# A change to a kernel

A Trainium2 kernel in Tile for eight cores. Each change is traced through the code before it is run; then its result is given, and at the end why.

## The inputs

From the reference program:

~~~python
D_MODEL = 2048
BATCH = 1
SEQ = 256
DEPTH = 2
N_EVEN = (DEPTH + 1) // 2
N_ODD = DEPTH // 2
DN_ALPHA = (2.0 * DEPTH) ** 0.25
DN_BETA = (8.0 * DEPTH) ** -0.25
LN_EPS = 1e-5
CS_BLOCK = 128
POOL_WIDTH = D_MODEL // 2
POOL_WINDOWS = (2, 4, 8, 16)
POOL_GROUPS = len(POOL_WINDOWS)
POOL_GROUP_DIM = POOL_WIDTH // POOL_GROUPS
SB_HEADS = 8
SB_HEAD_DIM = (D_MODEL - POOL_WIDTH) // SB_HEADS
SB_WIDTH = SB_HEADS * SB_HEAD_DIM
SB_BLOCK = 128
EVEN_IN = POOL_WIDTH + 3 * SB_WIDTH
EVEN_MIX = POOL_WIDTH + SB_WIDTH
SGU_WIDTH = D_MODEL
SGU_GROUPS = 8
SGU_GROUP_DIM = SGU_WIDTH // SGU_GROUPS
SGU_CHUNK = 128
ODD_IN = 2 * SGU_WIDTH
FFN_DIM = 5632
N_EXPERTS = 8
TOP_K = 2
EXPERT_DIM = 1408
kernel_name = 'hybrid_pool_stickbreak_sgu_moe_deepnorm'
_first_inputs = setup_float32
_narrow_inputs = setup_float32
~~~

The reference program's inputs, by name, type and shape, before any split over the cores:

~~~text
x: bfloat16 [1, 256, 2048]
even_w_in: bfloat16 [1, 2048, 4096]
even_pool_w: bfloat16 [1, 4, 256, 256]
even_pool_scale: bfloat16 [1, 1024]
even_w_out: bfloat16 [1, 2048, 2048]
even_ln1_g: bfloat16 [1, 2048]
even_ln1_b: bfloat16 [1, 2048]
even_ffn_w_gu: bfloat16 [1, 2048, 11264]
even_ffn_w_down: bfloat16 [1, 5632, 2048]
even_ln2_g: bfloat16 [1, 2048]
even_ln2_b: bfloat16 [1, 2048]
odd_w_in: bfloat16 [1, 2048, 4096]
odd_sgu_ln_g: bfloat16 [1, 2048]
odd_sgu_ln_b: bfloat16 [1, 2048]
odd_sgu_w: bfloat16 [1, 8, 128, 128]
odd_sgu_b: bfloat16 [1, 8, 128]
odd_w_out: bfloat16 [1, 2048, 2048]
odd_ln1_g: bfloat16 [1, 2048]
odd_ln1_b: bfloat16 [1, 2048]
odd_router: bfloat16 [1, 2048, 8]
odd_moe_w_gu: bfloat16 [1, 8, 2048, 2816]
odd_moe_w_down: bfloat16 [1, 8, 1408, 2048]
odd_ln2_g: bfloat16 [1, 2048]
odd_ln2_b: bfloat16 [1, 2048]
~~~

## The kernel

This version passes the check below. Lines that stand in the diff are not repeated here, as marked.

~~~python
import math
import numpy as np
from concourse import mybir
# ... lines 4 to 9 stand in the diff
G8 = [list(range(8))]
ALPHA = 4.0 ** 0.25
EPS = 1e-5
NEG = -30000.0
A8 = ("core_a", "core_b", "hbm")
def input_shard_spec():
    return {
        "even_pool_w": (None, ("core_a", "core_b"), None, "hbm"),
        "even_pool_scale": (None, A8),
        "odd_sgu_ln_g": (None, A8),
        "odd_sgu_ln_b": (None, A8),
        "odd_sgu_w": (None, A8, None, None),
        "odd_sgu_b": (None, A8, None),
        "odd_moe_w_gu": (None, A8, None, None),
        "odd_moe_w_down": (None, A8, None, None),
    }
def _tables():
    import ml_dtypes
    bf = ml_dtypes.bfloat16
    s = np.arange(256)[:, None]
    t = np.arange(256)[None, :]
    band = np.zeros((8, 128, 2, 256), np.float32)
    for r in range(8):
        w = (2, 4, 8, 16)[r // 2]
        m = ((s <= t) & (s > t - w)) / np.minimum(t + 1, w) - (s == t)
        band[r] = m.reshape(2, 128, 256).transpose(1, 0, 2)
    ident = np.eye(128, dtype=np.float32)
    sel = (np.arange(128)[:, None] % 16 == np.arange(16)[None, :]).astype(np.float32)
    j = np.arange(128)[:, None]
    k = np.arange(128)[None, :]
    tri_ge = (j >= k).astype(np.float32)
    msk = np.zeros((128, 384), np.float32)
# ... lines 42 to 50 stand in the diff
    return band.astype(bf), cf, cb, oh
def kernel(tc, ins, outs):
    nc = tc.nc
    V, S, P, T = nc.vector, nc.scalar, nc.gpsimd, nc.tensor
    band_np, cf_np, cb_np, oh_np = _tables()
    band_d = nc.inline_tensor(band_np, "band")
    cf_d = nc.inline_tensor(cf_np, "cf")
    cb_d = nc.inline_tensor(cb_np, "cb")
    oh_d = nc.inline_tensor(oh_np, "oh")
    pid = nc.sync.partition_id()
    from contextlib import ExitStack
    es = ExitStack()
    cpool = es.enter_context(tc.sbuf_pool(name="const", bufs=1))
    wa = es.enter_context(tc.sbuf_pool(name="wa", bufs=16))
    wb = es.enter_context(tc.sbuf_pool(name="wb", bufs=11))
    ap_ = es.enter_context(tc.sbuf_pool(name="acts", bufs=1))
    pmm = es.enter_context(tc.psum_pool(name="pmm", bufs=2))
    pbig = es.enter_context(tc.psum_pool(name="pbig", bufs=4))
    psm = es.enter_context(tc.psum_pool(name="psm", bufs=2))
    def WA(name):
# ... lines 71 to 170 stand in the diff
        flip[0] ^= 1
        if flip[0]:
# ... lines 173 to 194 stand in the diff
        xr = ap_.tile([128, 16, 16], F32, name=f"xr{nm}{h}", tag=f"xr{h}")
        V.scalar_tensor_tensor(out=xr[:], in0=own, scalar=ALPHA, in1=px[:], op0=ALU.mult, op1=ALU.add)
        sq = ap_.tile([128, 16, 16], F32, name=f"sq{nm}{h}", tag=f"sq{h}")
        S.activation(sq[:], xr[:], ACT.Square)
        st = ap_.tile([128, 32], F32, name=f"st{nm}{h}", tag=f"st{h}")
        V.tensor_reduce(out=st[:, 0:16], in_=xr[:].rearrange("p c a -> p a c"), axis=AX.X, op=ALU.add)
# ... lines 201 to 222 stand in the diff
            pt = pbig.tile([128, 8, 128], BF, name=f"pt{h}{b}", tag="big")
# ... lines 224 to 407 stand in the diff
~~~

## The check

Each version is built for the chip and then run in the instruction-level simulator with its race detector on. The run must end, and the outputs must be finite and agree with the reference within bounds. A version can fail by a data race, a semaphore race, a deadlock, NaN or inf, wrong values, a read of memory that it has not written, or a refusal by the build. The simulator fills memory that was never written with NaN and refuses most reads of bytes that still belong to an earlier tile. Tile gives a tile its slot at its first write; tiles of one tag take their slots in the order in which the code first writes them, while other ready work may be reordered; a deadlock over slots is found when the kernel is built.

## Change 1, to the kernel above

~~~diff
--- before.py
+++ after.py
@@ -4,6 +4,7 @@
 import concourse.bass as bass
 BF = mybir.dt.bfloat16
 F32 = mybir.dt.float32
+I32 = mybir.dt.int32
 ACT = mybir.ActivationFunctionType
 ALU = mybir.AluOpType
 AX = mybir.AxisListType
@@ -42,9 +43,11 @@
     strict = np.where(j < k, 0.0, NEG)
     msk[:, 0:128] = strict
     msk[:, 256:384] = strict
-    cf = np.concatenate([tri_ge, np.ones((128, 128)), msk, np.full((128, 128), 1.0 / 2048)], 1).astype(np.float32)
+    cf = np.concatenate([tri_ge, np.ones((128, 128)), msk, np.full((128, 128), 1.0 / 2048),
+                         np.broadcast_to(np.arange(256), (128, 256))], 1).astype(np.float32)
     trile = (j <= k).astype(np.float32)
-    cb = np.concatenate([ident, sel, trile], 1).astype(bf)
+    trilt = (j < k).astype(np.float32)
+    cb = np.concatenate([ident, sel, trile, trilt, np.ones((128, 128))], 1).astype(bf)
     oh = np.zeros((8, 128, 8), np.float32)
     for r in range(8):
         oh[r, :, r] = 1.0
@@ -71,100 +74,107 @@
         return wa.tile([128, 2816], BF, name=name, tag="wa")
     def WB(name):
         return wb.tile([128, 2048], BF, name=name, tag="wb")
+    chain = []
+    DEPTH = 3
+    def wload(out, in_):
+        i = nc.sync.dma_start(out=out, in_=in_)
+        if len(chain) >= DEPTH:
+            tc.add_manual_dep(i.ins, chain[-DEPTH].ins.name,
+                              mybir.DependencyInfo(mybir.DependencyClass.Sync, mybir.DependencyReason.DATA),
+                              reason="pace")
+        chain.append(i)
+        return i
     x = ins["x"][0]
-    cb = cpool.tile([128, 272], BF, name="cb")
+    cb = cpool.tile([128, 528], BF, name="cb")
     nc.scalar.dma_start(out=cb[:], in_=cb_d[:, :])
-    ident, sel, trile = cb[:, 0:128], cb[:, 128:144], cb[:, 144:272]
+    ident, sel, trile, trilt, ones_b = cb[:, 0:128], cb[:, 128:144], cb[:, 144:272], cb[:, 272:400], cb[:, 400:528]
     xt0 = WB("xt0")
     xt1 = WB("xt1")
     nc.sync.dma_start(out=xt0[:], in_=x[0:128, :])
     nc.sync.dma_start(out=xt1[:], in_=x[128:256, :])
-    xo = WB("xo")
-    for h in range(2):
-        nc.sync.dma_start(out=xo[h * 16:(h + 1) * 16, :], in_=x[bass.ds(pid * 16 + h * 128, 16), :])
     win = ins["even_w_in"][0].rearrange("(c p) f -> p c f", p=128)
-    g256 = (pid >> 1) * 256
-    wpv, wqk = [], []
+    wqk = []
     for i in range(4):
-        tpv = WA(f"wpv{i}")
-        v = tpv[:, 0:1536].rearrange("p (c f) -> p c f", c=4)
-        nc.sync.dma_start(out=v[:, :, 0:256], in_=win[:, 4 * i:4 * i + 4, bass.ds(g256, 256)])
-        nc.sync.dma_start(out=v[:, :, 256:384], in_=win[:, 4 * i:4 * i + 4, bass.ds(pid * 128 + 3072, 128)])
-        wpv.append(v)
-        vq = tpv[:, 1536:2560].rearrange("p (c f) -> p c f", c=4)
-        nc.sync.dma_start(out=vq[:, :, 0:128], in_=win[:, 4 * i:4 * i + 4, bass.ds(pid * 128 + 1024, 128)])
-        nc.sync.dma_start(out=vq[:, :, 128:256], in_=win[:, 4 * i:4 * i + 4, bass.ds(pid * 128 + 2048, 128)])
-        wqk.append(vq)
-    cf = cpool.tile([128, 768], F32, name="cf")
-    nc.scalar.dma_start(out=cf[:], in_=cf_d[:, :])
-    tri_ge, ones, amask, meanm = cf[:, 0:128], cf[:, 128:256], cf[:, 256:640], cf[:, 640:768]
+        t = WB(f"wqk{i}")
+        v = t[:].rearrange("p (c f) -> p c f", c=4)
+        for s_ in range(3):
+            nc.sync.dma_start(out=v[:, :, s_ * 128:(s_ + 1) * 128], in_=win[:, 4 * i:4 * i + 4, bass.ds(pid * 128 + 1024 * (s_ + 1), 128)])
+        wqk.append(v)
+    cf = cpool.tile([128, 1024], F32, name="cf")
+    nc.sync.dma_start(out=cf[:], in_=cf_d[:, :])
+    tri_ge, ones, amask, meanm, iota = cf[:, 0:128], cf[:, 128:256], cf[:, 256:640], cf[:, 640:768], cf[:, 768:1024]
+    wp = []
+    for i in range(2):
+        t = WB(f"wp{i}")
+        v = t[:].rearrange("p (c f) -> p c f", c=8)
+        nc.sync.dma_start(out=v[:], in_=win[:, 8 * i:8 * i + 8, bass.ds((pid >> 1) * 256, 256)])
+        wp.append(v)
     band = cpool.tile([128, 2, 256], BF, name="band")
     nc.sync.dma_start(out=band[:], in_=band_d[bass.ds(pid, 1)].rearrange("a p h t -> (a p) h t"))
-    oh = cpool.tile([128, 8], F32, name="oh")
-    nc.sync.dma_start(out=oh[:], in_=oh_d[bass.ds(pid, 1)].rearrange("a p e -> (a p) e"))
     poolw = cpool.tile([128, 2, 128], BF, name="poolw")
-    nc.scalar.dma_start(out=poolw[:], in_=ins["even_pool_w"][0, 0].rearrange("(j p) d -> p j d", p=128))
-    def vec(name, n, src):
-        t = cpool.tile([128, n], BF, name=name + "b")
-        nc.scalar.dma_start(out=t[:], in_=src.rearrange("(c p) -> p c", p=128))
-        f = cpool.tile([128, n], F32, name=name)
-        P.tensor_copy(out=f[:], in_=t[:])
-        return f
-    pscale = vec("pscale", 1, ins["even_pool_scale"][0])
-    lng, lnb = {}, {}
-    for k in ("even_ln1", "even_ln2", "odd_ln1", "odd_ln2"):
-        lng[k] = vec(k + "g", 16, ins[k + "_g"][0])
-        lnb[k] = vec(k + "b", 16, ins[k + "_b"][0])
+    nc.sync.dma_start(out=poolw[:], in_=ins["even_pool_w"][0, 0].rearrange("(j p) d -> p j d", p=128))
+    vrow = cpool.tile([128, 128], BF, name="vrow")
+    prow = cpool.tile([16, 128], BF, name="prow")
+    lnk = ("even_ln1", "even_ln2", "odd_ln1", "odd_ln2")
+    for q, k in enumerate(lnk):
+        for e, sfx in enumerate("gb"):
+            nc.sync.dma_start(out=vrow[(2 * q + e) * 16:(2 * q + e + 1) * 16, :], in_=ins[f"{k}_{sfx}"][0].rearrange("(c p) -> c p", p=128))
+    nc.sync.dma_start(out=prow[0:1, :], in_=ins["even_pool_scale"][0:1, :])
     wo = [WB("wo0"), WB("wo1")]
-    nc.sync.dma_start(out=wo[0][:], in_=ins["even_w_out"][0, bass.ds(pid * 128, 128), :])
-    nc.sync.dma_start(out=wo[1][:], in_=ins["even_w_out"][0, bass.ds(pid * 128 + 1024, 128), :])
+    wload(wo[0][:], ins["even_w_out"][0, bass.ds(pid * 128, 128), :])
+    wload(wo[1][:], ins["even_w_out"][0, bass.ds(pid * 128 + 1024, 128), :])
+    xo = WB("xo")
+    for h in range(2):
+        nc.sync.dma_start(out=xo[h * 16:(h + 1) * 16, :], in_=x[bass.ds(pid * 16 + h * 128, 16), :])
     gusrc = ins["even_ffn_w_gu"][0].rearrange("(c p) f -> p c f", p=128)
     fgu = []
     for i in range(8):
         t = WA(f"fgu{i}")
         v = t[:].rearrange("p (c f) -> p c f", c=2)
-        nc.sync.dma_start(out=v[:, :, 0:704], in_=gusrc[:, 2 * i:2 * i + 2, bass.ds(pid * 704, 704)])
-        nc.sync.dma_start(out=v[:, :, 704:1408], in_=gusrc[:, 2 * i:2 * i + 2, bass.ds(pid * 704 + 5632, 704)])
+        for u in range(2):
+            wload(v[:, :, u * 704:(u + 1) * 704], gusrc[:, 2 * i:2 * i + 2, bass.ds(pid * 704 + u * 5632, 704)])
         fgu += [v[:, 0, :], v[:, 1, :]]
+    oh = cpool.tile([128, 8], F32, name="oh")
+    nc.sync.dma_start(out=oh[:], in_=oh_d[bass.ds(pid, 1)].rearrange("a p e -> (a p) e"))
+    rw = cpool.tile([128, 16, 8], BF, name="rw")
+    nc.sync.dma_start(out=rw[:], in_=ins["odd_router"][0].rearrange("(c p) e -> p c e", p=128))
+    sg = cpool.tile([128, 256], BF, name="sg")
+    sb_ = cpool.tile([128, 256], BF, name="sb_")
+    nc.sync.dma_start(out=sg[:], in_=ins["odd_sgu_ln_g"][0:1, :].broadcast_to([128, 256]))
+    nc.sync.dma_start(out=sb_[:], in_=ins["odd_sgu_ln_b"][0:1, :].broadcast_to([128, 256]))
+    sbs = cpool.tile([128, 128], BF, name="sbs")
+    nc.sync.dma_start(out=sbs[:], in_=ins["odd_sgu_b"][0, 0:1, :].broadcast_to([128, 128]))
+    sw = cpool.tile([128, 128], BF, name="sw")
+    nc.sync.dma_start(out=sw[:], in_=ins["odd_sgu_w"][0, 0])
     fd = []
     for j in range(6):
         t = WB(f"fd{j}")
         n = 128 if j < 5 else 64
         if n == 64:
             V.memset(t[64:128, :], 0.0)
-        nc.sync.dma_start(out=t[0:n, :], in_=ins["even_ffn_w_down"][0, bass.ds(pid * 704 + j * 128, n), :])
+        wload(t[0:n, :], ins["even_ffn_w_down"][0, bass.ds(pid * 704 + j * 128, n), :])
         fd.append(t)
     wou, wod = [], []
     osrc = ins["odd_w_in"][0].rearrange("(c p) f -> p c f", p=128)
     for i in range(4):
         t = WB(f"wodd{i}")
         v = t[:].rearrange("p (c f) -> p c f", c=4)
-        nc.sync.dma_start(out=v[:, :, 0:256], in_=osrc[:, 4 * i:4 * i + 4, bass.ds(pid * 256, 256)])
-        nc.sync.dma_start(out=v[:, :, 256:512], in_=osrc[:, 4 * i:4 * i + 4, bass.ds(pid * 256 + 2048, 256)])
+        for u in range(2):
+            wload(v[:, :, u * 256:(u + 1) * 256], osrc[:, 4 * i:4 * i + 4, bass.ds(pid * 256 + u * 2048, 256)])
         wou += [v[:, k, :] for k in range(4)]
     for j in range(2):
         t = WB(f"wodo{j}")
-        nc.sync.dma_start(out=t[:], in_=ins["odd_w_out"][0, bass.ds(pid * 256 + j * 128, 128), :])
+        wload(t[:], ins["odd_w_out"][0, bass.ds(pid * 256 + j * 128, 128), :])
         wod.append(t)
-    sg = cpool.tile([128, 256], BF, name="sg")
-    sb_ = cpool.tile([128, 256], BF, name="sb_")
-    nc.scalar.dma_start(out=sg[:], in_=ins["odd_sgu_ln_g"][0:1, :].broadcast_to([128, 256]))
-    nc.scalar.dma_start(out=sb_[:], in_=ins["odd_sgu_ln_b"][0:1, :].broadcast_to([128, 256]))
-    sbs = cpool.tile([128, 128], BF, name="sbs")
-    nc.scalar.dma_start(out=sbs[:], in_=ins["odd_sgu_b"][0, 0:1, :].broadcast_to([128, 128]))
-    sw = cpool.tile([128, 128], BF, name="sw")
-    nc.scalar.dma_start(out=sw[:], in_=ins["odd_sgu_w"][0, 0])
-    rw = cpool.tile([128, 16, 8], BF, name="rw")
-    nc.scalar.dma_start(out=rw[:], in_=ins["odd_router"][0].rearrange("(c p) e -> p c e", p=128))
     mgu = []
     for c in range(16):
         t = WA(f"mgu{c}")
-        nc.sync.dma_start(out=t[:], in_=ins["odd_moe_w_gu"][0, 0, c * 128:(c + 1) * 128, :])
+        wload(t[:], ins["odd_moe_w_gu"][0, 0, c * 128:(c + 1) * 128, :])
         mgu.append(t)
     md = []
     for j in range(11):
         t = WB(f"md{j}")
-        nc.sync.dma_start(out=t[:], in_=ins["odd_moe_w_down"][0, 0, j * 128:(j + 1) * 128, :])
+        wload(t[:], ins["odd_moe_w_down"][0, 0, j * 128:(j + 1) * 128, :])
         md.append(t)
     flip = [0]
     def evac(out, in_):
@@ -173,22 +183,28 @@
             V.tensor_copy(out=out, in_=in_)
         else:
             S.activation(out, in_, ACT.Copy)
-    mhalf = cpool.tile([128, 16], F32, name="mhalf")
-    V.memset(mhalf[:], -0.5)
+    epst = cpool.tile([128, 1], F32, name="epst")
+    V.memset(epst[:], EPS)
+    one1 = cpool.tile([1, 1], F32, name="one1")
+    V.memset(one1[:], 1.0)
+    junk = cpool.tile([1, 1], F32, name="junk")
+    def table(func, dep):
+        S.activation(junk[:], dep, func, bias=one1[:], scale=0.0)
+    def exchange(h, dst, src, **kw):
+        with tc.collective(replica_groups=G8, shared_outs=[dst], sems=1, stream=f"s{h}") as cc:
+            cc.remote_dma_broadcast_einops(dst, src, remote_sem=cc.sems[0], **kw)
+            cc.wait_inc(cc.sems[0], 16, acquire=[dst])
     def rs_half(h, part, recv):
-        with tc.collective(replica_groups=G8, shared_outs=[recv[:]], sems=1) as cc:
-            cc.remote_dma_broadcast_einops(recv[:], part[:], remote_sem=cc.sems[0],
-                                           rearrange="R (S a) f -> S (R a) f", sizes={"a": 16})
-            cc.wait_inc(cc.sems[0], 16, acquire=[recv[:]])
+        exchange(h, recv[:], part, rearrange="R (S a) f -> S (R a) f", sizes={"a": 16})
     def ag_half(h, dst, src):
-        with tc.collective(replica_groups=G8, shared_outs=[dst], sems=1) as cc:
-            cc.remote_dma_broadcast_einops(dst, src, remote_sem=cc.sems[0], repeat="R p f -> S p R f")
-            cc.wait_inc(cc.sems[0], 16, acquire=[dst])
+        exchange(h, dst, src, repeat="R p f -> S p R f")
     def bc_tok(ap):
         return ap.unsqueeze(1).broadcast_to([128, 16, 16])
     def bc_ch(ap):
         return ap.unsqueeze(2).broadcast_to([128, 16, 16])
-    def ln_half(h, recv, own, lnk, out_f32, out_bf, nm):
+    def ln_half(h, recv, own, lk, out_bf, out_f32, nm):
+        gk = vt[:, 32 * lk:32 * lk + 16]
+        bk = vt[:, 32 * lk + 16:32 * lk + 32]
         px = psm.tile([128, 16, 16], F32, name=f"px{nm}{h}", tag="sm")
         for c in range(16):
             T.matmul(px[:, c, :], lhsT=recv[:, c * 128:(c + 1) * 128], rhs=sel, start=True, stop=True)
@@ -201,22 +217,23 @@
         V.tensor_reduce(out=st[:, 16:32], in_=sq[:].rearrange("p c a -> p a c"), axis=AX.X, op=ALU.add)
         pst = psm.tile([128, 32], F32, name=f"pst{nm}{h}", tag="sm")
         T.matmul(pst[:], lhsT=meanm, rhs=st[:], start=True, stop=True)
-        m = ap_.tile([128, 32], F32, name=f"m{nm}{h}", tag=f"m{h}")
+        m = ap_.tile([128, 32], F32, name=f"m{nm}{h}", tag=f"mst{h}")
         V.tensor_copy(out=m[:], in_=pst[:])
         v2 = ap_.tile([128, 16], F32, name=f"v2{nm}{h}", tag=f"v2{h}")
         V.tensor_tensor(out=v2[:], in0=m[:, 0:16], in1=m[:, 0:16], op=ALU.mult)
         V.tensor_tensor(out=v2[:], in0=m[:, 16:32], in1=v2[:], op=ALU.subtract)
-        V.tensor_scalar(out=v2[:], in0=v2[:], scalar1=0.0, scalar2=EPS, op0=ALU.max, op1=ALU.add)
+        V.tensor_scalar(out=v2[:], in0=v2[:], scalar1=0.0, scalar2=None, op0=ALU.max)
         rstd = ap_.tile([128, 16], F32, name=f"rs{nm}{h}", tag=f"rs{h}")
-        P.tensor_tensor(out=rstd[:], in0=v2[:], in1=mhalf[:], op=ALU.pow)
+        S.activation(rstd[:], v2[:], ACT.Sqrt, bias=epst[:])
         V.tensor_tensor(out=xr[:], in0=xr[:], in1=bc_tok(m[:, 0:16]), op=ALU.subtract)
+        V.reciprocal(out=rstd[:], in_=rstd[:])
         V.tensor_tensor(out=xr[:], in0=xr[:], in1=bc_tok(rstd[:]), op=ALU.mult)
-        V.tensor_tensor(out=xr[:], in0=xr[:], in1=bc_ch(lng[lnk][:]), op=ALU.mult)
+        V.tensor_tensor(out=xr[:], in0=xr[:], in1=bc_ch(gk), op=ALU.mult)
+        V.tensor_tensor(out=out_bf, in0=xr[:], in1=bc_ch(bk), op=ALU.add)
         if out_f32 is not None:
-            V.tensor_tensor(out=out_f32, in0=xr[:], in1=bc_ch(lnb[lnk][:]), op=ALU.add)
-            S.activation(out_bf, out_f32, ACT.Copy)
-        else:
-            V.tensor_tensor(out=out_bf, in0=xr[:], in1=bc_ch(lnb[lnk][:]), op=ALU.add)
+            V.tensor_tensor(out=out_f32, in0=xr[:], in1=bc_ch(bk), op=ALU.add)
+        return rstd
+    table(ACT.Softplus, one1[:])
     xT = ap_.tile([128, 2, 16, 128], BF, name="xT", tag="xT")
     for h, xt in enumerate((xt0, xt1)):
         for b in range(2):
@@ -224,184 +241,291 @@
             for c in range(8):
                 T.transpose(pt[:, c, :], xt[:, (b * 8 + c) * 128:(b * 8 + c + 1) * 128], ident)
             evac(xT[:, h, b * 8:(b + 1) * 8, :], pt[:])
-    own = ap_.tile([128, 2, 16, 16], F32, name="own")
-    po = psm.tile([128, 16, 32], BF, name="po", tag="sm")
+    qk = ap_.tile([128, 2, 256], BF, name="qk", tag="u0")
+    pqs = [pmm.tile([128, 2, 128], F32, name=f"pq{j}", tag="mm") for j in range(2)]
+    pvs = [pbig.tile([128, 128], F32, name=f"pv{h}", tag="big") for h in range(2)]
     for c in range(16):
-        T.transpose(po[:, c, :], xo[0:32, c * 128:(c + 1) * 128], ident[0:32, 0:32])
-    for h in range(2):
-        V.tensor_copy(out=own[:, h], in_=po[:, :, h * 16:(h + 1) * 16])
-    qk = ap_.tile([128, 2, 256], BF, name="qk")
+        w = wqk[c // 4][:, c % 4, :]
+        for j in range(2):
+            T.matmul(pqs[j][:], lhsT=w[:, j * 128:(j + 1) * 128], rhs=xT[:, :, c, :], start=c == 0, stop=c == 15)
+        for h in range(2):
+            T.matmul(pvs[h][:], lhsT=xT[:, h, c, :], rhs=w[:, 256:384], start=c == 0, stop=c == 15)
     for j in range(2):
-        pq = pmm.tile([128, 2, 128], F32, name=f"pq{j}", tag="mm")
-        for c in range(16):
-            T.matmul(pq[:], lhsT=wqk[c // 4][:, c % 4, j * 128:(j + 1) * 128], rhs=xT[:, :, c, :], start=c == 0, stop=c == 15)
-        evac(qk[:, j, :], pq[:].rearrange("p h t -> p (h t)"))
-    pv = ap_.tile([128, 2, 384], BF, name="pv")
-    for h in range(2):
-        pp = pmm.tile([128, 384], F32, name=f"pp{h}", tag="mm")
-        for c in range(16):
-            T.matmul(pp[:], lhsT=xT[:, h, c, :], rhs=wpv[c // 4][:, c % 4, :], start=c == 0, stop=c == 15)
-        evac(pv[:, h, :], pp[:])
+        evac(qk[:, j, :], pqs[j][:].rearrange("p h t -> p (h t)"))
+    vv = ap_.tile([128, 2, 128], BF, name="vv", tag="x1")
+    for h in range(2):
+        evac(vv[:, h, :], pvs[h][:])
     zz = psm.tile([128, 384], F32, name="zz", tag="sm")
     T.matmul(zz[:, 0:256], lhsT=qk[:, 1, 0:128], rhs=qk[:, 0, :], start=True, stop=True)
     T.matmul(zz[:, 256:384], lhsT=qk[:, 1, 128:256], rhs=qk[:, 0, 128:256], start=True, stop=True)
-    zs = ap_.tile([128, 384], F32, name="zs")
+    zs = ap_.tile([128, 384], F32, name="zs", tag="g0")
     V.scalar_tensor_tensor(out=zs[:], in0=zz[:], scalar=1.0 / math.sqrt(128.0), in1=amask, op0=ALU.mult, op1=ALU.add)
-    sp = ap_.tile([128, 384], F32, name="sp")
+    sp = ap_.tile([128, 384], F32, name="sp", tag="g1")
     S.activation(sp[:], zs[:], ACT.Softplus)
+    table(ACT.Exp, zs[0:1, 0:1])
     ss = psm.tile([128, 384], F32, name="ss", tag="sm")
     T.matmul(ss[:, 256:384], lhsT=tri_ge, rhs=sp[:, 256:384], start=True, stop=True)
     T.matmul(ss[:, 0:128], lhsT=tri_ge, rhs=sp[:, 0:128], start=True, stop=True)
     T.matmul(ss[:, 128:256], lhsT=tri_ge, rhs=sp[:, 128:256], start=True, stop=False)
     T.matmul(ss[:, 128:256], lhsT=ones, rhs=sp[:, 256:384], start=False, stop=True)
     V.tensor_tensor(out=zs[:], in0=zs[:], in1=ss[:], op=ALU.subtract)
-    aa = ap_.tile([128, 384], BF, name="aa")
+    aa = ap_.tile([128, 384], BF, name="aa", tag="x0")
     S.activation(aa[:], zs[:], ACT.Exp)
-    mixT = ap_.tile([128, 2, 256], BF, name="mixT")
-    dT = ap_.tile([128, 2, 256], BF, name="dT")
+    pp = ap_.tile([128, 2, 256], BF, name="pp", tag="u1")
+    for h in range(2):
+        ppp = pbig.tile([128, 256], F32, name=f"ppp{h}", tag="big")
+        for c in range(16):
+            T.matmul(ppp[:], lhsT=xT[:, h, c, :], rhs=wp[c // 8][:, c % 8, :], start=c == 0, stop=c == 15)
+        evac(pp[:, h, :], ppp[:])
+    mixT = ap_.tile([128, 2, 256], BF, name="mixT", tag="m1")
+    dT = ap_.tile([128, 2, 256], BF, name="dT", tag="m0")
     pd = psm.tile([128, 2, 256], F32, name="pd", tag="sm")
     for j in range(2):
-        T.matmul(pd[:, j, 0:128], lhsT=pv[:, 0, j * 128:(j + 1) * 128], rhs=band[:, 0, 0:128], start=True, stop=True)
-        T.matmul(pd[:, j, 128:256], lhsT=pv[:, 0, j * 128:(j + 1) * 128], rhs=band[:, 0, 128:256], start=True, stop=False)
-        T.matmul(pd[:, j, 128:256], lhsT=pv[:, 1, j * 128:(j + 1) * 128], rhs=band[:, 1, 128:256], start=False, stop=True)
+        T.matmul(pd[:, j, 0:128], lhsT=pp[:, 0, j * 128:(j + 1) * 128], rhs=band[:, 0, 0:128], start=True, stop=True)
+        T.matmul(pd[:, j, 128:256], lhsT=pp[:, 0, j * 128:(j + 1) * 128], rhs=band[:, 0, 128:256], start=True, stop=False)
+        T.matmul(pd[:, j, 128:256], lhsT=pp[:, 1, j * 128:(j + 1) * 128], rhs=band[:, 1, 128:256], start=False, stop=True)
     V.tensor_copy(out=dT[:], in_=pd[:])
+    vt = cpool.tile([128, 129], F32, name="vt")
+    pvt = psm.tile([128, 130], BF, name="pvt", tag="sm")
+    T.transpose(pvt[:, 0:128], vrow[:], ident)
+    T.transpose(pvt[:, 128:129], prow[0:1, :], ident[0:1, 0:1])
+    V.tensor_copy(out=vt[:], in_=pvt[:, 0:129])
     py = pmm.tile([128, 256], F32, name="py", tag="mm")
     for j in range(2):
         T.matmul(py[:], lhsT=poolw[:, j, :], rhs=dT[:, j, :], start=j == 0, stop=j == 1)
-    V.tensor_scalar(out=mixT[:, 0, :], in0=py[:], scalar1=pscale[:], scalar2=None, op0=ALU.mult)
+    V.tensor_scalar(out=mixT[:, 0, :], in0=py[:], scalar1=vt[:, 128:129], scalar2=None, op0=ALU.mult)
     pov = pmm.tile([128, 256], F32, name="pov", tag="mm")
-    T.matmul(pov[:, 0:128], lhsT=pv[:, 0, 256:384], rhs=aa[:, 0:128], start=True, stop=True)
-    T.matmul(pov[:, 128:256], lhsT=pv[:, 0, 256:384], rhs=aa[:, 128:256], start=True, stop=False)
-    T.matmul(pov[:, 128:256], lhsT=pv[:, 1, 256:384], rhs=aa[:, 256:384], start=False, stop=True)
+    T.matmul(pov[:, 0:128], lhsT=vv[:, 0, :], rhs=aa[:, 0:128], start=True, stop=True)
+    T.matmul(pov[:, 128:256], lhsT=vv[:, 0, :], rhs=aa[:, 128:256], start=True, stop=False)
+    T.matmul(pov[:, 128:256], lhsT=vv[:, 1, :], rhs=aa[:, 256:384], start=False, stop=True)
     V.tensor_copy(out=mixT[:, 1, :], in_=pov[:])
-    def out_proj(h, lhs_list, rhs_list, nm, gate=None):
-        part = ap_.tile([128, 2048], BF, name=f"part{nm}{h}", tag=f"part{h}")
+    own = ap_.tile([128, 2, 16, 16], F32, name="own")
+    po = psm.tile([128, 16, 32], BF, name="po", tag="sm")
+    for c in range(16):
+        T.transpose(po[:, c, :], xo[0:32, c * 128:(c + 1) * 128], ident[0:32, 0:32])
+    for h in range(2):
+        V.tensor_copy(out=own[:, h], in_=po[:, :, h * 16:(h + 1) * 16])
+    def out_proj(h, lhs_list, rhs_list, nm):
+        part = ap_.tile([128, 2064], BF, name=f"part{nm}{h}", tag=f"part{h}")
         n = len(lhs_list)
         pb = [pbig.tile([128, 512], F32, name=f"pb{nm}{h}{q}", tag="big") for q in range(4)]
         for i in range(n):
             for q in range(4):
                 T.matmul(pb[q][:], lhsT=lhs_list[i], rhs=rhs_list[i][:, q * 512:(q + 1) * 512], start=i == 0, stop=i == n - 1)
         for q in range(4):
-            o = part[:, q * 512:(q + 1) * 512]
-            if gate is None:
-                evac(o, pb[q][:])
-            elif q % 2:
-                V.tensor_scalar(out=o, in0=pb[q][:], scalar1=gate, scalar2=None, op0=ALU.mult)
+            evac(part[:, q * 512:(q + 1) * 512], pb[q][:])
+        recv = ap_.tile([128, 2048], BF, name=f"recv{nm}{h}", tag=f"recv{h}")
+        rs_half(h, part[:, 0:2048], recv)
+        return recv
+    class Norm:
+        def __init__(self, nm, own_in, lk, tokmajor=False):
+            self.nm, self.own_in, self.lk, self.tm = nm, own_in, lk, tokmajor
+            self.own = ap_.tile([128, 2, 16, 16], F32, name=f"own{nm}", tag="ownB" if nm in ("a", "c") else "own")
+            self.obf = [ap_.tile([128, 16, 16], BF, name=f"obf{nm}{h}", tag=f"obf{h}") for h in range(2)]
+            if not tokmajor:
+                self.hall = [ap_.tile([128, 8, 16, 16], BF, name=f"hall{nm}{h}", tag=f"hall{h}") for h in range(2)]
             else:
-                S.activation(o, pb[q][:], ACT.Copy, scale=gate)
-        recv = ap_.tile([128, 2048], BF, name=f"recv{nm}{h}", tag=f"recv{h}")
-        rs_half(h, part, recv)
-        return recv
-    def norm_and_gather(recvs, own_in, lnk, nm, compact=False):
-        o = ap_.tile([128, 2, 16, 16], F32, name=f"own{nm}", tag="ownB" if nm in ("a", "c") else "own")
-        obf = ap_.tile([128, 2, 16, 16], BF, name=f"obf{nm}", tag="obf")
-        hall = ap_.tile([128, 2, 8, 16, 16], BF, name=f"hall{nm}", tag="hall")
-        for h in range(2):
-            ln_half(h, recvs[h], own_in[:, h], lnk, o[:, h], obf[:, h], nm)
-            ag_half(h, hall[:, h].rearrange("p r c a -> p r (c a)"), obf[:, h].rearrange("p c a -> p (c a)"))
-        if not compact:
-            return o, hall
-        hc = ap_.tile([128, 2, 16, 128], BF, name=f"hc{nm}", tag="xT")
-        for h in range(2):
-            V.tensor_copy(out=hc[:, h].rearrange("p c (r a) -> p c r a", a=16), in_=hall[:, h].rearrange("p r c a -> p c r a"))
-        return o, hall, hc
+                self.hall = [ap_.tile([128, 2064], BF, name=f"htm{nm}{h}", tag=f"hall{h}") for h in range(2)]
+        def run(self, h, recv, nxt):
+            table(ACT.Sqrt, recv[0:1, 0:1])
+            rstd = ln_half(h, recv, self.own_in[:, h], self.lk, self.obf[h][:], self.own[:, h], self.nm)
+            table(nxt, rstd[0:1, 0:1])
+            if not self.tm:
+                ag_half(h, self.hall[h][:].rearrange("p r c a -> p r (c a)"), self.obf[h][:].rearrange("p c a -> p (c a)"))
+            else:
+                tm = ap_.tile([16, 2064], BF, name=f"tmc{h}", tag=f"part{h}")
+                to_token_major(h, self.obf[h], tm, "c")
+                pl = psm.tile([16, 8], F32, name=f"pl{h}", tag="sm")
+                for c in range(16):
+                    T.matmul(pl[:], lhsT=self.obf[h][:, c, :], rhs=rw[:, c, :], start=c == 0, stop=c == 15)
+                V.tensor_copy(out=tm[:, 2048:2064].bitcast(F32), in_=pl[:])
+                exchange(h, self.hall[h][:].bitcast(F32), tm[:].bitcast(F32), repeat="R a f -> S (R a) f")
+    def to_token_major(h, src, tm, nm):
+        for b in range(2):
+            pf = psm.tile([16, 8, 128], BF, name=f"pf{nm}{h}{b}", tag="sm")
+            for c in range(8):
+                T.transpose(pf[:, c, :], src[:, b * 8 + c, :], ident)
+            evac(tm[:, b * 1024:(b + 1) * 1024], pf[:].rearrange("p c d -> p (c d)"))
     recvs = [out_proj(h, [mixT[:, j, h * 128:(h + 1) * 128] for j in range(2)], wo, "a") for h in range(2)]
-    own, hall = norm_and_gather(recvs, own, "even_ln1", "a")
+    na = Norm("a", own, 0)
+    for h in range(2):
+        na.run(h, recvs[h], ACT.Silu)
     actT = ap_.tile([128, 11, 256], BF, name="actT", tag="actT")
     V.memset(actT[64:128, 5, :], 0.0)
-    def gate_up(wlist, hall, nchunks, tail, F, nm):
-        for j in range(nchunks):
-            pg = pmm.tile([128, 2, 256], F32, name=f"pg{nm}{j}", tag="mm")
-            m = 128 if (j < nchunks - 1 or not tail) else tail
+    recvs = []
+    for h in range(2):
+        for j in range(6):
+            pg = pmm.tile([128, 2, 128], F32, name=f"pgf{h}{j}", tag="mm")
+            m = 128 if j < 5 else 64
             for u in range(2):
                 for c in range(16):
-                    T.matmul(pg[0:m, u, :], lhsT=wlist[c][:, u * F + j * 128:u * F + j * 128 + m],
-                             rhs=hall[:, :, :, c, :], start=c == 0, stop=c == 15)
-            sl = ap_.tile([128, 256], F32, name=f"sl{nm}{j}", tag=f"sl{j % 2}")
+                    T.matmul(pg[0:m, u, :], lhsT=fgu[c][:, u * 704 + j * 128:u * 704 + j * 128 + m],
+                             rhs=na.hall[h][:, :, c, :], start=c == 0, stop=c == 15)
+            sl = ap_.tile([128, 128], F32, name=f"slf{h}{j}", tag=f"slf{j % 2}")
             S.activation(sl[0:m, :], pg[0:m, 0, :], ACT.Silu)
-            V.tensor_tensor(out=actT[0:m, j, :], in0=sl[0:m, :], in1=pg[0:m, 1, :], op=ALU.mult)
-    gate_up(fgu, hall, 6, 64, 704, "f")
-    recvs = [out_proj(h, [actT[:, j, h * 128:(h + 1) * 128] for j in range(6)], fd, "b") for h in range(2)]
-    own, hall, hc = norm_and_gather(recvs, own, "even_ln2", "b", True)
+            V.tensor_tensor(out=actT[0:m, j, h * 128:(h + 1) * 128], in0=sl[0:m, :], in1=pg[0:m, 1, :], op=ALU.mult)
+        recvs.append(out_proj(h, [actT[:, j, h * 128:(h + 1) * 128] for j in range(6)], fd, "b"))
+    nb = Norm("b", na.own, 1)
+    for h in range(2):
+        nb.run(h, recvs[h], ACT.Gelu_apprx_tanh)
     pw = psm.tile([128, 128], BF, name="pw", tag="sm")
     T.transpose(pw[:], sw[:], ident)
     wT = ap_.tile([128, 128], BF, name="wT")
     V.tensor_tensor(out=wT[:], in0=pw[:], in1=trile, op=ALU.mult)
-    uT = ap_.tile([128, 2, 256], F32, name="uT")
-    vg = ap_.tile([128, 2, 256], F32, name="vg")
-    bst = ap_.tile([128, 12], F32, name="bst")
-    for h in range(2):
+    recvs = []
+    st1 = []
+    hcs = ap_.tile([128, 2, 16, 128], BF, name="hcs", tag="xT")
+    for h in range(2):
+        hc = hcs[:, h]
+        V.tensor_copy(out=hc.rearrange("p c (r a) -> p c r a", a=16), in_=nb.hall[h][:].rearrange("p r c a -> p c r a"))
         pvv = pmm.tile([128, 256], F32, name=f"pvv{h}", tag="mm")
         for c in range(16):
-            T.matmul(pvv[:], lhsT=hc[:, h, c, :], rhs=wou[c][:, 256:512], start=c == 0, stop=c == 15)
-        S.activation(vg[:, h, :], pvv[:], ACT.Gelu_apprx_tanh)
-        V.bn_stats(out=bst[:, h * 6:(h + 1) * 6], in_=vg[:, h, :])
-    ball = ap_.tile([128, 8, 12], F32, name="ball")
-    ag_half(0, ball[:], bst[:])
-    for j in range(2):
-        pu = pmm.tile([128, 256], F32, name=f"pu{j}", tag="mm")
-        for c in range(16):
-            T.matmul(pu[:], lhsT=wou[c][:, j * 128:(j + 1) * 128], rhs=hall[:, :, :, c, :], start=c == 0, stop=c == 15)
-        S.activation(uT[:, j, :], pu[:], ACT.Gelu_apprx_tanh)
-    mv = ap_.tile([128, 2, 2], F32, name="mv")
-    rst2 = ap_.tile([128, 2], F32, name="rst2")
-    vln = ap_.tile([128, 2, 256], BF, name="vln")
-    for h in range(2):
-        V.bn_aggr(out=mv[:, h, :], in_=ball[:, :, h * 6:(h + 1) * 6])
-    V.tensor_scalar(out=rst2[:], in0=mv[:, :, 1], scalar1=EPS, scalar2=None, op0=ALU.add)
-    P.tensor_tensor(out=rst2[:], in0=rst2[:], in1=mhalf[:, 0:2], op=ALU.pow)
-    for h in range(2):
-        V.tensor_scalar(out=vg[:, h, :], in0=vg[:, h, :], scalar1=mv[:, h, 0:1], scalar2=rst2[:, h:h + 1], op0=ALU.subtract, op1=ALU.mult)
-        V.tensor_tensor(out=vg[:, h, :], in0=vg[:, h, :], in1=sg[:], op=ALU.mult)
-        V.tensor_tensor(out=vln[:, h, :], in0=vg[:, h, :], in1=sb_[:], op=ALU.add)
-    mx = ap_.tile([128, 2, 256], BF, name="mx")
-    for j in range(2):
-        pm = psm.tile([128, 2, 128], F32, name=f"pm{j}", tag="sm")
-        for h in range(2):
-            T.matmul(pm[:, h, :], lhsT=vln[:, h, j * 128:(j + 1) * 128], rhs=wT[:], start=True, stop=True)
-        tmp = ap_.tile([128, 2, 128], F32, name=f"mt{j}", tag=f"mt{j}")
+            T.matmul(pvv[:], lhsT=hc[:, c, :], rhs=wou[c][:, 256:512], start=c == 0, stop=c == 15)
+        vg = ap_.tile([128, 256], F32, name=f"vg{h}", tag=f"g{h}")
+        S.activation(vg[:], pvv[:], ACT.Gelu_apprx_tanh)
+        bst = ap_.tile([128, 6], F32, name=f"bst{h}")
+        V.bn_stats(out=bst[:], in_=vg[:])
+        ball = ap_.tile([128, 8, 6], F32, name=f"ball{h}")
+        ag_half(h, ball[:], bst[:])
+        pu = pmm.tile([128, 2, 128], F32, name=f"pu{h}", tag="mm")
+        for j in range(2):
+            for c in range(16):
+                T.matmul(pu[:, j, :], lhsT=wou[c][:, j * 128:(j + 1) * 128], rhs=hc[:, c, :], start=c == 0, stop=c == 15)
+        uT = ap_.tile([128, 2, 128], F32, name=f"uT{h}", tag=f"u{h}")
+        S.activation(uT[:], pu[:], ACT.Gelu_apprx_tanh)
+        st1.append((vg, ball, uT))
+    for h in range(2):
+        vg, ball, uT = st1[h]
+        mv = ap_.tile([128, 2], F32, name=f"mv{h}")
+        V.bn_aggr(out=mv[:], in_=ball[:].rearrange("p r f -> p (r f)"))
+        rst2 = ap_.tile([128, 1], F32, name=f"rst2{h}")
+        S.activation(rst2[:], mv[:, 1:2], ACT.Sqrt, bias=epst[:])
+        V.reciprocal(out=rst2[:], in_=rst2[:])
+        V.tensor_scalar(out=vg[:], in0=vg[:], scalar1=mv[:, 0:1], scalar2=rst2[:], op0=ALU.subtract, op1=ALU.mult)
+        V.tensor_tensor(out=vg[:], in0=vg[:], in1=sg[:], op=ALU.mult)
+        vln = ap_.tile([128, 256], BF, name=f"vln{h}")
+        V.tensor_tensor(out=vln[:], in0=vg[:], in1=sb_[:], op=ALU.add)
+        pm = psm.tile([128, 2, 128], F32, name=f"pm{h}", tag="sm")
+        for j in range(2):
+            T.matmul(pm[:, j, :], lhsT=vln[:, j * 128:(j + 1) * 128], rhs=wT[:], start=True, stop=True)
+        tmp = ap_.tile([128, 2, 128], F32, name=f"mt{h}", tag=f"m{h}")
         V.tensor_tensor(out=tmp[:], in0=pm[:], in1=sbs[:].unsqueeze(1).broadcast_to([128, 2, 128]), op=ALU.add)
-        V.tensor_tensor(out=mx[:, j, :], in0=tmp[:].rearrange("p h t -> p (h t)"), in1=uT[:, j, :], op=ALU.mult)
-    recvs = [out_proj(h, [mx[:, j, h * 128:(h + 1) * 128] for j in range(2)], wod, "c") for h in range(2)]
-    own, hall, hc = norm_and_gather(recvs, own, "odd_ln1", "c", True)
+        mx = ap_.tile([128, 2, 128], BF, name=f"mx{h}", tag=f"x{h}")
+        V.tensor_tensor(out=mx[:], in0=tmp[:], in1=uT[:], op=ALU.mult)
+        recvs.append(out_proj(h, [mx[:, j, :] for j in range(2)], wod, "c"))
+    nn = Norm("c", nb.own, 2, tokmajor=True)
+    for h in range(2):
+        nn.run(h, recvs[h], ACT.Exp)
     gates = ap_.tile([128, 2], F32, name="gates")
-    for h in range(2):
-        pl = psm.tile([128, 8], F32, name=f"pl{h}", tag="sm")
-        for c in range(16):
-            T.matmul(pl[:], lhsT=hc[:, h, c, :], rhs=rw[:, c, :], start=c == 0, stop=c == 15)
-        lg = ap_.tile([128, 8], F32, name=f"lg{h}")
-        V.tensor_copy(out=lg[:], in_=pl[:])
+    mk = ap_.tile([128, 2], F32, name="mk")
+    mkb = ap_.tile([128, 2], BF, name="mkb")
+    for h in range(2):
+        lg = nn.hall[h][:, 2048:2064].bitcast(F32)
         mx8 = ap_.tile([128, 8], F32, name=f"mx8{h}")
-        V.max(out=mx8[:], in_=lg[:])
+        V.max(out=mx8[:], in_=lg)
         le = ap_.tile([128, 1], F32, name=f"le{h}")
         jk = ap_.tile([128, 8], F32, name=f"jk{h}")
-        V.tensor_tensor(out=jk[:], in0=lg[:], in1=oh[:], op=ALU.mult)
+        V.tensor_tensor(out=jk[:], in0=lg, in1=oh[:], op=ALU.mult)
         V.tensor_reduce(out=le[:], in_=jk[:], axis=AX.X, op=ALU.add)
+        V.tensor_scalar(out=mk[:, h:h + 1], in0=le[:], scalar1=mx8[:, 1:2], scalar2=None, op0=ALU.is_ge)
+        V.tensor_copy(out=mkb[:, h:h + 1], in_=mk[:, h:h + 1])
         e3 = ap_.tile([128, 2], F32, name=f"e3{h}")
         V.tensor_scalar(out=e3[:, 0:1], in0=mx8[:, 1:2], scalar1=mx8[:, 0:1], scalar2=None, op0=ALU.subtract)
         V.tensor_scalar(out=e3[:, 1:2], in0=le[:], scalar1=mx8[:, 0:1], scalar2=None, op0=ALU.subtract)
         S.activation(e3[:], e3[:], ACT.Exp)
         V.tensor_scalar(out=e3[:, 0:1], in0=e3[:, 0:1], scalar1=1.0, scalar2=None, op0=ALU.add)
         V.reciprocal(out=e3[:, 0:1], in_=e3[:, 0:1])
-        mk = ap_.tile([128, 1], F32, name=f"mk{h}")
-        V.tensor_scalar(out=mk[:], in0=le[:], scalar1=mx8[:, 1:2], scalar2=None, op0=ALU.is_ge)
-        V.tensor_tensor(out=mk[:], in0=mk[:], in1=e3[:, 0:1], op=ALU.mult)
-        V.tensor_tensor(out=gates[:, h:h + 1], in0=mk[:], in1=e3[:, 1:2], op=ALU.mult)
+        V.tensor_tensor(out=gates[:, h:h + 1], in0=e3[:, 1:2], in1=e3[:, 0:1], op=ALU.mult)
+    ppos = psm.tile([128, 4], F32, name="ppos", tag="sm")
+    T.matmul(ppos[:, 0:1], lhsT=trilt, rhs=mkb[:, 0:1], start=True, stop=True)
+    T.matmul(ppos[:, 1:2], lhsT=trilt, rhs=mkb[:, 1:2], start=True, stop=False)
+    T.matmul(ppos[:, 1:2], lhsT=ones_b, rhs=mkb[:, 0:1], start=False, stop=True)
+    T.matmul(ppos[:, 2:3], lhsT=ones_b, rhs=mkb[:, 0:1], start=True, stop=False)
+    T.matmul(ppos[:, 2:3], lhsT=ones_b, rhs=mkb[:, 1:2], start=False, stop=True)
+    pos = ap_.tile([128, 2], F32, name="pos")
+    V.tensor_copy(out=pos[:], in_=ppos[:, 0:2])
+    cnt_f = ap_.tile([1, 2], F32, name="cnt_f")
+    V.tensor_scalar(out=cnt_f[:, 0:1], in0=ppos[0:1, 2:3], scalar1=1.0, scalar2=None, op0=ALU.max)
+    V.tensor_scalar(out=cnt_f[:, 1:2], in0=ppos[0:1, 2:3], scalar1=128.5, scalar2=None, op0=ALU.is_ge)
+    V.tensor_scalar(out=cnt_f[:, 1:2], in0=cnt_f[:, 1:2], scalar1=511.0, scalar2=1.0, op0=ALU.mult, op1=ALU.add)
+    cnt = ap_.tile([1, 2], I32, name="cnt")
+    V.tensor_copy(out=cnt[:], in_=cnt_f[:])
+    regs = {}
+    for nm, eng in (("T", T), ("S", S), ("V", V)):
+        n = eng.value_load(cnt[0:1, 0:1], min_val=1, max_val=256)
+        r0 = eng.shape_register(0)
+        eng.move_shape([r0], [[(1, n)]])
+        b = eng.value_load(cnt[0:1, 1:2], min_val=1, max_val=512)
+        r1 = eng.shape_register(1)
+        eng.move_shape([r1], [[(1, b)]])
+        regs[nm] = (r0, r1)
+    oneh = ap_.tile([128, 2, 256], BF, name="oneh", tag="g0")
+    for h in range(2):
+        V.tensor_scalar(out=oneh[:, h, :], in0=iota, scalar1=pos[:, h:h + 1], scalar2=mk[:, h:h + 1], op0=ALU.is_equal, op1=ALU.mult)
+    hg = ap_.tile([128, 16, 256], BF, name="hg", tag="xT")
+    for c2 in range(8):
+        pgt = pmm.tile([128, 2, 256], F32, name=f"pgt{c2}", tag="mm")
+        for k in range(2):
+            c = c2 * 2 + k
+            for h in range(2):
+                T.matmul(pgt[:, k, :], lhsT=nn.hall[h][:, c * 128:(c + 1) * 128], rhs=oneh[:, h, :], start=h == 0, stop=h == 1)
+        evac(hg[:, c2 * 2:c2 * 2 + 2, :], pgt[:])
+    table(ACT.Silu, hg[0:1, 0, 0:1])
+    ohT = ap_.tile([128, 2, 2, 128], BF, name="ohT", tag="g1")
+    pot = psm.tile([128, 2, 2, 128], BF, name="pot", tag="sm")
+    for b in range(2):
+        for h in range(2):
+            T.transpose(pot[:, b, h, :], oneh[:, h, b * 128:(b + 1) * 128], ident)
+    V.tensor_copy(out=ohT[:], in_=pot[:])
+    rT, rS = regs["T"], regs["S"]
     actT = ap_.tile([128, 11, 256], BF, name="actT2", tag="actT")
-    gate_up(mgu, hall, 11, 0, 1408, "m")
-    recvs = [out_proj(h, [actT[:, j, h * 128:(h + 1) * 128] for j in range(11)], md, "d", gate=gates[:, h:h + 1]) for h in range(2)]
-    fin = ap_.tile([128, 2, 16, 16], BF, name="fin")
-    for h in range(2):
-        ln_half(h, recvs[h], own[:, h], "odd_ln2", None, fin[:, h], "z")
-        tm = ap_.tile([16, 2048], BF, name=f"tm{h}", tag=f"part{h}")
-        for b in range(2):
-            pf = psm.tile([16, 8, 128], BF, name=f"pf{h}{b}", tag="sm")
-            for c in range(8):
-                T.transpose(pf[:, c, :], fin[:, h, b * 8 + c, :], ident)
-            evac(tm[:, b * 1024:(b + 1) * 1024], pf[:].rearrange("p c d -> p (c d)"))
-        og = ap_.tile([128, 2048], BF, name=f"og{h}", tag=f"recv{h}")
-        with tc.collective(replica_groups=G8, shared_outs=[og[:]], sems=1) as cc:
-            cc.remote_dma_broadcast_einops(og[:], tm[:], remote_sem=cc.sems[0], repeat="R a f -> S (R a) f")
-            cc.wait_inc(cc.sems[0], 16, acquire=[og[:]])
+    sls = [ap_.tile([128, 256], F32, name=f"slm{j}", tag=f"u{j}") for j in range(2)]
+    for s_ in sls:
+        V.memset(s_[:], 0.0)
+    for j in range(11):
+        pg = pmm.tile([128, 2, 256], F32, name=f"pgm{j}", tag="mm")
+        for u in range(2):
+            for c in range(16):
+                T.matmul(pg[:, u, :].shape_from_register(rT[0]), lhsT=mgu[c][:, u * 1408 + j * 128:u * 1408 + (j + 1) * 128],
+                         rhs=hg[:, c, :].shape_from_register(rT[0]), start=c == 0, stop=c == 15)
+        sl = sls[j % 2]
+        S.activation(sl[:].shape_from_register(rS[0]), pg[:, 0, :].shape_from_register(rS[0]), ACT.Silu)
+        V.tensor_tensor(out=actT[:, j, :], in0=sl[:], in1=pg[:, 1, :], op=ALU.mult)
+    ys = []
+    for b in range(2):
+        y = ap_.tile([128, 2048], BF, name=f"y{b}", tag=f"hall{b}")
+        pb = [pbig.tile([128, 512], F32, name=f"pbd{b}{q}", tag="big") for q in range(4)]
+        for i in range(11):
+            for q in range(4):
+                o, r = pb[q][:], md[i][:, q * 512:(q + 1) * 512]
+                if b:
+                    o, r = o.shape_from_register(rT[1]), r.shape_from_register(rT[1])
+                T.matmul(o, lhsT=actT[:, i, b * 128:(b + 1) * 128], rhs=r, start=i == 0, stop=i == 10)
+        for q in range(4):
+            evac(y[:, q * 512:(q + 1) * 512], pb[q][:])
+        ys.append(y)
+    recvs = []
+    for h in range(2):
+        part = ap_.tile([128, 2064], BF, name=f"partd{h}", tag=f"part{h}")
+        for q in range(4):
+            pb = pbig.tile([128, 512], F32, name=f"pbs{h}{q}", tag="big")
+            T.matmul(pb[:], lhsT=ohT[:, 0, h, :], rhs=ys[0][:, q * 512:(q + 1) * 512], start=True, stop=False)
+            T.matmul(pb[:].shape_from_register(rT[1]), lhsT=ohT[:, 1, h, :], rhs=ys[1][:, q * 512:(q + 1) * 512].shape_from_register(rT[1]), start=False, stop=True)
+            o = part[:, q * 512:(q + 1) * 512]
+            if q % 2:
+                V.tensor_scalar(out=o, in0=pb[:], scalar1=gates[:, h:h + 1], scalar2=None, op0=ALU.mult)
+            else:
+                S.activation(o, pb[:], ACT.Copy, scale=gates[:, h:h + 1])
+        recv = ap_.tile([128, 2048], BF, name=f"recvd{h}", tag=f"recv{h}")
+        rs_half(h, part[:, 0:2048], recv)
+        recvs.append(recv)
+    for h in range(2):
+        fin = ap_.tile([128, 16, 16], BF, name=f"fin{h}", tag=f"obf{h}")
+        table(ACT.Sqrt, recvs[h][0:1, 0:1])
+        ln_half(h, recvs[h], nn.own[:, h], 3, fin[:], None, "z")
+        tm = ap_.tile([16, 2064], BF, name=f"tm{h}", tag=f"part{h}")
+        to_token_major(h, fin, tm, "z")
+        og = ap_.tile([128, 2048], BF, name=f"og{h}", tag=f"hall{h}")
+        exchange(h, og[:], tm[:, 0:2048], repeat="R a f -> S (R a) f")
         nc.sync.dma_start(out=outs[0][0, h * 128:(h + 1) * 128, :], in_=og[:])
     es.close()
~~~

### Trace

1. The hunks in order.
 - Header: `I32` is added.
 - Tables: `cf` grows to 1024 columns (iota at 768:1024). `cb` grows to 128+16+128+128+128 = 528.
 - Loads: `wload` paces sync-queue loads three deep. `wqk` and `wp` move into tag "wb" (11 slots). Small vectors become `vrow`/`prow`, turned into `vt` by transposes.
 - Norm: the Pool `pow` becomes `Sqrt` plus `reciprocal`; `table` warms activation tables; exchanges get stream `s{h}`.
 - Body: many tiles share tags u0/u1, x0/x1, g0/g1, m0/m1, xT, hall, part.
 - MoE: tokens are compacted by `oneh`, counts go into registers, and matmuls and one activation take shapes from registers.

2. Tag "wb". First-write order is xt0, xt1, wqk0-3, wp0-1, wo0-1, xo = 11 tiles, which fill it. fd0-5 then follow the release of xt0, xt1, wqk0-3; wodd0-3 and wodo0 follow the releases of wp0, wp1, wo0, wo1 and xo; wodo1 follows fd0; md0 follows later fd tiles. Does a load needed before such a release sit behind one that waits? xt, wqk, wp, cf, band, vrow, wo, xo, fgu, oh, rw, sg and sw are all coded before fd0. `V.memset(t[64:128, :], 0.0)` for fd5 now needs wqk3 released, and that needs VectorE evacuations. Other ready work may be reordered past it, so there is no cycle.

3. Tag "wa": 8 fgu plus mgu0-7 fill 16 slots. mgu8 onward wait for the even FFN to finish with fgu, whose fd operands lie earlier in the chain. Each paced load depends on `chain[-DEPTH]`, an older load, so those edges point backwards.

4. SBUF space. wa 16×5632 = 90112; wb 11×4096 = 45056; constants about 9.3 kB; acts about 61 kB (xT 8192, part 8256, recv 8192, hall 8256, actT 5632, and smaller ones). The sum is about 201 KiB against the roughly 208 KiB that the Trainium skill's SBUF page gives as usable. It fits.

5. PSUM. pmm 2 + pbig 4 + psm 2 = 8 banks. The largest tiles are 2048 bytes (`pd`, `pf`, `pgm`, `pb`). `pqs` and `pvs` keep four accumulation groups open at once, but in four banks. Groups inside `pgt`, `pg`, `pu` and `ppos` run one after another, so a later start clears only bits that a finished group no longer needs.

6. `pvt`. The second transpose writes a single bf16 column at 128. The Trainium skill's PSUM page says an odd count zeroes the half-word after the last element. That is column 129, inside the 130-wide tile and outside `pvt[:, 0:129]`. `ident[0:1, 0:1]` matches one input partition. `vrow` receives 8×16 = 128 rows before its transpose, so `vt` is whole and the slices 32·lk select g, then b.

7. `table`: scale 0.0 with bias `one1` gives func(1) into `junk`. The read operands are written earlier (`zs`, `recv`, `rstd`, `hg`), and all are finite. `Sqrt` with `epst` has v2 clamped at 0. VectorE `reciprocal` follows on the same tile.

8. Token-major exchange. `tm` columns 0:2048 come from `to_token_major` and 2048:2064 from `pl` as 8 fp32. Seen as fp32 it is 1032 columns, into `hall` of the same width. Row R·16+a matches the tokens of `xo`, so `lg` and the `lhsT` for `pgt` agree in token order.

9. Routing. `mk` marks top-2 membership. `ppos` column 0 is the exclusive prefix for half 0; column 1 adds half 0's total; column 2 is the full count. iota equal to `pos` times `mk` gives a one-hot. The gate's mask now lives in `oneh`/`ohT`. The formulas hold. cnt[0] = max(count,1), called n; cnt[1] is 1 when count ≤ 128, else 512. With 256 tokens, top 2 of 8, the mean n is 64, so n < 256 on practically every core and b = 1 is usual.

10. The register-shaped gate-up. `T.matmul(pg[:, u, :].shape_from_register(rT[0]), ...)` writes columns 0..n-1 of `pg[:, 0, :]` and `pg[:, 1, :]`. Take n = 64: of 256 columns in each half, 64 are written. The activation reads 64 of `pg[:, 0, :]`; `sl` beyond 64 is 0 from `V.memset(s_[:], 0.0)`. Then `V.tensor_tensor(out=actT[:, j, :], in0=sl[:], in1=pg[:, 1, :], op=ALU.mult)` takes no register shape: it reads 256 columns of `pg[:, 1, :]`. Who wrote columns 64..255 under the name `pgm0`? No line does: no memset touches `pg`.

11. What lies there? Tag "mm" has two slots; `pgt6` and `pgt7` held them before and wrote all 512 columns. So `pgm0` (j = 0) reads 192 columns per partition of an earlier `pgt` tile. In a middle trip, j = 5, the slot still holds those bytes past n, because every earlier `pgm` also wrote only n columns per half; at j = 10 likewise. The values are finite and multiplied by 0, so the arithmetic would be right and no NaN would arise. But the check names this read: most reads of bytes that still belong to an earlier tile are refused.

12. Is it repeated? With b = 1, `T.matmul(o, ...)` writes one column of `pbd1q`, whose four "big" slots were `pbd0q`'s. `evac(y[:, q * 512:(q + 1) * 512], pb[q][:])` reads 512 columns: 511 are those of `pbd0q`. Later reads of `ys[1]` use one column only, so the result is again numerically harmless, yet the read occurs.

13. Remaining places. `pbs` begins with a full 512-column start matmul, so its evacuation reads written bytes; the second matmul adds 0 into column 0. `actT2` is written over all 11×256 columns. `regs["V"]` is loaded and unused. `part[:, 2048:2064]` is read only where `tm` fills it. Tags hall (htm, y, og), part (partc, tmc, partd, tm) and own/ownB release before their next first write.

14. Forecast. Slots, space, pacing and values close. The unclosed fault is step 10's full-width read of a partly written PSUM tile; it occurs on any schedule wherever n < 256, and precedes step 12's. It should be refused as a read of another tile's data. The chance of passing rests on whether the checker credits a register-shaped write with its full width, in which case the zeros would give correct values.

Verdict before the run: it reads memory that it has not written, or goes out of bounds (chance of passing: 33 in 100).

### Result

The version read memory that it had not written, or went out of bounds.

~~~text
concourse.bass_interp.WorkerFailure: Worker process crashed during simulation: 1 (exit code 1), 2 (exit code 1), 3 (exit code 1), 4 (exit code 1), 5 (exit code 1), 6 (exit code 1), 7 (exit code 1), 8 (exit code 1)
Worker 1 raised RuntimeError: Attempt to read data for psum tensor pgm0_1818 (id: 89) accessed memory that's potentially conflicting with
- pgt6_1793 (line 467, id: 86)
(The other workers' errors are in this exception's `raised`, and on stderr.)
~~~

## Trying a fix

Steps 10 and 11 found it: `pgm0_1818` (id 89) is the partly written tile, and `pgt6_1793` (line 467, id 86) is the earlier owner of its "mm" slot. The repair here writes every column read; step 12's `pbd1` tiles get the same.

~~~diff
--- before.py
+++ after.py
@@ -485,4 +485,5 @@
     for j in range(11):
         pg = pmm.tile([128, 2, 256], F32, name=f"pgm{j}", tag="mm")
+        V.memset(pg[:], 0.0)
         for u in range(2):
             for c in range(16):
@@ -496,4 +497,7 @@
         y = ap_.tile([128, 2048], BF, name=f"y{b}", tag=f"hall{b}")
         pb = [pbig.tile([128, 512], F32, name=f"pbd{b}{q}", tag="big") for q in range(4)]
+        if b:
+            for q in range(4):
+                V.memset(pb[q][:], 0.0)
         for i in range(11):
             for q in range(4):
~~~

The memsets own all 512 fp32 columns before the matmuls, whose `start` overwrites the shaped part, so both full-width reads find zeros or results. No space is added, and first writes keep their order, so slots should not deadlock. The new risk is the dependency between each memset and a register-shaped matmul; a fault in the final exchange or in the register-shaped accumulation into `pbs` could also have been hidden. Chance of passing: 77 in 100.

The patched version passed the check.

The run confirms that the patched version passes; it was not run on a chip. The memset of each `pgm` tile cures the fault: the wide product now reads bytes written under its own name. The patch adds an order: the matmuls into each `pgm` and `pbd1` tile must wait for a VectorE memset, even where the shapes are full. The `pbd1` hunk was not tested alone. `regs["V"]` stays unused.

## Why change 1 failed

The deciding rule is the check's own: most reads of bytes that still belong to an earlier tile are refused, this product's among them, and a register-shaped write covers only the columns that its register counts. Before the change, the matmuls in `gate_up` wrote `pg[0:m, u, :]` over all 256 columns, so the product's full-width read was covered.

By the code a chip would not be harmed (not run). `sl` is 0 past n, and the `pgt` tiles themselves are 0 there, because `oneh` has no one in a column at or above the count. The product is 0 either way, so only the checker objects.

The trace in hindsight. Steps 10 and 11 decided it, and they hold. The n = 64 used there is an assumed mean, 256·2/8; any n below 256 gives the fault. Step 14's doubt is settled: the checker does not credit a register-shaped write with its full width. Step 12's second read, 512 columns of the `pbd1` tiles after one-column writes, was never reached by the first run. In the patched version it finds zeros past column 0, from the memset under `if b:`.

To carry over. When the writes into a tile are cut to a register-held shape, check that every later reader of the tile stays inside that shape, or that whatever it reads past the shape was written under the tile's own name first.
